# Attention and feed-forward working tiles moved into phase-scoped SBUF pools, with the next layer's value projection moved to the start of that layer

A Trainium2 kernel in Tile, reviewed for correctness before it was run.

## The reference

~~~python
import math
import jax, jax.numpy as jnp
from jax import lax
import numpy as np
D_MODEL = 1024
BATCH = 1
SEQ = 512
DEPTH = 2
HEAD_DIM = 64
A_HEADS = 6
A_PAIRS = ((128, 1), (512, 4), (2048, 16))
B_HEADS = 4
B_QK_DIM = 32
B_V_DIM = 2 * B_QK_DIM
C_HEADS = 6
C_Q_LORA = 256
C_KV_LORA = 128
C_NOPE = 64
C_ROPE = 32
C_V = 64
ROPE_THETA = 10000.0
MIX_WIDTH = (A_HEADS + B_HEADS + C_HEADS) * HEAD_DIM
A_COLS = 3 * A_HEADS * HEAD_DIM
B_COLS = B_HEADS * (2 * 2 * B_QK_DIM + B_V_DIM)
C_COLS = C_Q_LORA + C_KV_LORA + C_ROPE
IN_COLS = A_COLS + B_COLS + C_COLS
NUM_BUCKETS = 32
MAX_DISTANCE = 2048
BIAS_HEADS = A_HEADS + B_HEADS
FF_DIM = -(-8 * D_MODEL // (3 * 256)) * 256
Q_BLOCK = 128
DEEPNORM_ALPHA = (2 * DEPTH) ** 0.25
DEEPNORM_BETA = (8 * DEPTH) ** -0.25
LN_EPS = 1e-5
LATENT_EPS = 1e-6
SUBLN_EPS = 1e-5
kernel_name = "hybrid_dilated_diff_mla_deepnorm"
def layer_norm(x, g, b):
    xf = x.astype(jnp.float32)
    mu = jnp.mean(xf, axis=-1, keepdims=True)
    var = jnp.mean(jnp.square(xf - mu), axis=-1, keepdims=True)
    return ((xf - mu) * lax.rsqrt(var + LN_EPS) * g + b).astype(x.dtype)
def rms_norm(x, g, eps):
    xf = x.astype(jnp.float32)
    return (xf * lax.rsqrt(jnp.mean(xf * xf, axis=-1, keepdims=True) + eps) * g).astype(x.dtype)
def t5_bucket(dist):
    max_exact = NUM_BUCKETS // 2
    d = jnp.maximum(dist, 0)
    df = jnp.maximum(d, 1).astype(jnp.float32)
    large = max_exact + (jnp.log(df / max_exact) / math.log(MAX_DISTANCE / max_exact)
                         * (NUM_BUCKETS - max_exact)).astype(jnp.int32)
    large = jnp.minimum(large, NUM_BUCKETS - 1)
    return jnp.where(d < max_exact, d, large)
def apply_rope(x):
    S, half = x.shape[1], x.shape[-1] // 2
    inv = ROPE_THETA ** (-jnp.arange(half, dtype=jnp.float32) / half)
    ang = jnp.arange(S, dtype=jnp.float32)[:, None] * inv[None, :]
    cos, sin = jnp.cos(ang)[None, :, None, :], jnp.sin(ang)[None, :, None, :]
    xf = x.astype(jnp.float32)
    x1, x2 = xf[..., :half], xf[..., half:]
    return jnp.concatenate([x1 * cos - x2 * sin, x2 * cos + x1 * sin], axis=-1).astype(x.dtype)
def dilated_pair(q, k, v, bias_tab, window, dil):
    Bn, S, H, Dh = q.shape
    blk = window // dil
    L = S // dil
    nb = -(-L // blk)
    pad = nb * blk - L
    def to_blocks(a):
        a = a.reshape(Bn, L, dil, H, Dh)
        a = jnp.pad(a, ((0, 0), (0, pad), (0, 0), (0, 0), (0, 0)))
        return a.reshape(Bn, nb, blk, dil, H, Dh)
    def with_prev(a):
        prev = jnp.pad(a, ((0, 0), (1, 0), (0, 0), (0, 0), (0, 0), (0, 0)))[:, :nb]
        return jnp.concatenate([prev, a], axis=2)
    qb = to_blocks(q)
    kb = with_prev(to_blocks(k))
    vb = with_prev(to_blocks(v))
    rel = jnp.arange(blk)[:, None] + blk - jnp.arange(2 * blk)[None, :]
    band = (rel >= 0) & (rel <= blk)
    not_first = (jnp.arange(nb)[:, None, None] > 0) | (jnp.arange(2 * blk)[None, None, :] >= blk)
    mask = band[None] & not_first
    bias = bias_tab[t5_bucket(rel * dil)].astype(jnp.float32).transpose(2, 0, 1)
    s = jnp.einsum('bnqrhd,bnkrhd->bnrhqk', qb, kb).astype(jnp.float32) * (Dh ** -0.5) + bias
    s = jnp.where(mask[None, :, None, None], s, -jnp.inf)
    lse = jax.nn.logsumexp(s, axis=-1)
    p = jnp.exp(s - lse[..., None]).astype(v.dtype)
    o = jnp.einsum('bnrhqk,bnkrhd->bnqrhd', p, vb)
    o = o.reshape(Bn, nb * blk, dil, H, Dh)[:, :L].reshape(Bn, S, H, Dh)
    lse = lse.transpose(0, 1, 4, 2, 3).reshape(Bn, nb * blk, dil, H)[:, :L].reshape(Bn, S, H)
    return o, lse
def dilated_mixture(q, k, v, bias_tab):
    outs, lses = [], []
    for window, dil in A_PAIRS:
        o, lse = dilated_pair(q, k, v, bias_tab, window, dil)
        outs.append(o)
        lses.append(lse)
    w = jax.nn.softmax(jnp.stack(lses, axis=0), axis=0)
    o = jnp.sum(w[..., None] * jnp.stack(outs, axis=0).astype(jnp.float32), axis=0)
    return o.astype(q.dtype)
def sweep_query_blocks(block_fn, n_pos):
    o = lax.map(block_fn, jnp.arange(n_pos // Q_BLOCK))
    o = jnp.moveaxis(o, 0, 1)
    return o.reshape((o.shape[0], n_pos) + o.shape[3:])
def diff_attention(q1, q2, k1, k2, v, lam, bias_tab):
    S = q1.shape[1]
    scale = q1.shape[-1] ** -0.5
    kpos = jnp.arange(S)
    def block(i):
        start = i * Q_BLOCK
        sl = lambda a: lax.dynamic_slice_in_dim(a, start, Q_BLOCK, axis=1)
        rel = (start + jnp.arange(Q_BLOCK))[:, None] - kpos[None, :]
        causal = rel >= 0
        bias = bias_tab[t5_bucket(rel)].astype(jnp.float32).transpose(2, 0, 1)
        def probs(q, k):
            s = jnp.einsum('bqhd,bkhd->bhqk', sl(q), k).astype(jnp.float32) * scale + bias
            return jax.nn.softmax(jnp.where(causal, s, -jnp.inf), axis=-1)
        a = probs(q1, k1) - lam * probs(q2, k2)
        return jnp.einsum('bhqk,bkhd->bqhd', a.astype(v.dtype), v)
    return sweep_query_blocks(block, S)
def causal_attention(q, k, v):
    S = q.shape[1]
    scale = q.shape[-1] ** -0.5
    kpos = jnp.arange(S)
    def block(i):
        start = i * Q_BLOCK
        qs = lax.dynamic_slice_in_dim(q, start, Q_BLOCK, axis=1)
        causal = (start + jnp.arange(Q_BLOCK))[:, None] >= kpos[None, :]
        s = jnp.einsum('bqhd,bkhd->bhqk', qs, k).astype(jnp.float32) * scale
        p = jax.nn.softmax(jnp.where(causal, s, -jnp.inf), axis=-1)
        return jnp.einsum('bhqk,bkhd->bqhd', p.astype(v.dtype), v)
    return sweep_query_blocks(block, S)
def hybrid_layer(x, layer_idx, rel_bias, w_in, q_norm_g, kv_norm_g, w_uq, w_ukv,
                 diff_lambda, subln_g, w_o, ln1_g, ln1_b, ln2_g, ln2_b, w_gate, w_up, w_down):
    Bn, S, _ = x.shape
    proj = x @ w_in
    a_in, b_in, c_in = jnp.split(proj, [A_COLS, A_COLS + B_COLS], axis=-1)
    a = a_in.reshape(Bn, S, 3, A_HEADS, HEAD_DIM)
    o_a = dilated_mixture(a[:, :, 0], a[:, :, 1], a[:, :, 2], rel_bias[:, :A_HEADS])
    qk_cols = B_HEADS * 2 * B_QK_DIM
    bq = b_in[..., :qk_cols].reshape(Bn, S, B_HEADS, 2, B_QK_DIM)
    bk = b_in[..., qk_cols:2 * qk_cols].reshape(Bn, S, B_HEADS, 2, B_QK_DIM)
    bv = b_in[..., 2 * qk_cols:].reshape(Bn, S, B_HEADS, B_V_DIM)
    lam_init = 0.8 - 0.6 * math.exp(-0.3 * layer_idx)
    lf = diff_lambda.astype(jnp.float32)
    lam = jnp.exp(jnp.sum(lf[0] * lf[1])) - jnp.exp(jnp.sum(lf[2] * lf[3])) + lam_init
    o_b = diff_attention(bq[..., 0, :], bq[..., 1, :], bk[..., 0, :], bk[..., 1, :], bv, lam,
                         rel_bias[:, A_HEADS:])
    o_b = (rms_norm(o_b, subln_g, SUBLN_EPS) * (1.0 - lam_init)).astype(x.dtype)
    c_q, c_kv, k_r = jnp.split(c_in, [C_Q_LORA, C_Q_LORA + C_KV_LORA], axis=-1)
    q = (rms_norm(c_q, q_norm_g, LATENT_EPS) @ w_uq).reshape(Bn, S, C_HEADS, C_NOPE + C_ROPE)
    kv = (rms_norm(c_kv, kv_norm_g, LATENT_EPS) @ w_ukv).reshape(Bn, S, C_HEADS, C_NOPE + C_V)
    q_c = jnp.concatenate([q[..., :C_NOPE], apply_rope(q[..., C_NOPE:])], axis=-1)
    k_rope = apply_rope(k_r[:, :, None, :])
    k_c = jnp.concatenate([kv[..., :C_NOPE],
                           jnp.broadcast_to(k_rope, (Bn, S, C_HEADS, C_ROPE))], axis=-1)
    o_c = causal_attention(q_c, k_c, kv[..., C_NOPE:])
    heads = jnp.concatenate([o_a.reshape(Bn, S, -1), o_b.reshape(Bn, S, -1),
                             o_c.reshape(Bn, S, -1)], axis=-1)
    h = layer_norm(DEEPNORM_ALPHA * x + heads @ w_o, ln1_g, ln1_b)
    ffn = (jax.nn.silu(h @ w_gate) * (h @ w_up)) @ w_down
    return layer_norm(DEEPNORM_ALPHA * h + ffn, ln2_g, ln2_b)
def setup_inputs(seed: int = 0) -> dict:
    key = jax.random.key(seed)
    ks = jax.random.split(key, 20)
    f32 = jnp.float32
    nrm = lambda k, shape, scale: jax.random.normal(k, shape, f32) * scale
    return {
        "x": nrm(ks[0], (BATCH, SEQ, D_MODEL), 1.0),
        "rel_bias": nrm(ks[1], (NUM_BUCKETS, BIAS_HEADS), 0.5),
        "w_in": nrm(ks[2], (DEPTH, D_MODEL, IN_COLS), D_MODEL ** -0.5),
        "q_norm_g": 1.0 + nrm(ks[3], (DEPTH, C_Q_LORA), 0.05),
        "kv_norm_g": 1.0 + nrm(ks[4], (DEPTH, C_KV_LORA), 0.05),
        "w_uq": nrm(ks[5], (DEPTH, C_Q_LORA, C_HEADS * (C_NOPE + C_ROPE)), C_Q_LORA ** -0.5),
        "w_ukv": nrm(ks[6], (DEPTH, C_KV_LORA, C_HEADS * (C_NOPE + C_V)), C_KV_LORA ** -0.5),
        "diff_lambda": nrm(ks[7], (DEPTH, 4, B_QK_DIM), 0.1),
        "subln_g": 1.0 + nrm(ks[8], (DEPTH, B_V_DIM), 0.05),
        "w_o": nrm(ks[9], (DEPTH, MIX_WIDTH, D_MODEL), MIX_WIDTH ** -0.5 * DEEPNORM_BETA),
        "ln1_g": 1.0 + nrm(ks[10], (DEPTH, D_MODEL), 0.05),
        "ln1_b": nrm(ks[11], (DEPTH, D_MODEL), 0.02),
        "ln2_g": 1.0 + nrm(ks[12], (DEPTH, D_MODEL), 0.05),
        "ln2_b": nrm(ks[13], (DEPTH, D_MODEL), 0.02),
        "w_gate": nrm(ks[14], (DEPTH, D_MODEL, FF_DIM), D_MODEL ** -0.5),
        "w_up": nrm(ks[15], (DEPTH, D_MODEL, FF_DIM), D_MODEL ** -0.5),
        "w_down": nrm(ks[16], (DEPTH, FF_DIM, D_MODEL), FF_DIM ** -0.5 * DEEPNORM_BETA),
    }
def reference(x, rel_bias, w_in, q_norm_g, kv_norm_g, w_uq, w_ukv, diff_lambda, subln_g, w_o,
              ln1_g, ln1_b, ln2_g, ln2_b, w_gate, w_up, w_down):
    for l in range(DEPTH):
        x = hybrid_layer(x, l, rel_bias, w_in[l], q_norm_g[l], kv_norm_g[l], w_uq[l], w_ukv[l],
                         diff_lambda[l], subln_g[l], w_o[l], ln1_g[l], ln1_b[l], ln2_g[l], ln2_b[l],
                         w_gate[l], w_up[l], w_down[l])
    return x
_drawn_inputs = setup_inputs
def setup_inputs(seed=0):
    import zlib
    import numpy as np
    out = dict(_drawn_inputs(seed))
    spreads = {}
    factors = {'q_norm_g': 8.0, 'kv_norm_g': 8.0, 'diff_lambda': 5.035, 'subln_g': 5.611}
    for name, (base, spread) in spreads.items():
        noise = np.random.default_rng([zlib.crc32(name.encode()), seed]).standard_normal(out[name].shape)
        drawn = base * np.exp(spread * noise) if base else spread * noise
        out[name] = __import__('jax').numpy.asarray(drawn.astype(out[name].dtype))
    for name, factor in factors.items():
        out[name] = (out[name] * factor).astype(out[name].dtype)
    return out
~~~

## The kernel before

This version passed the check below.

~~~python
import math
from contextlib import ExitStack
from functools import partial
import concourse.bass as bass
import concourse.tile as tile
from concourse import mybir
from concourse._compat import with_exitstack
F32 = mybir.dt.float32
F32R = mybir.dt.float32r
AF = mybir.ActivationFunctionType
ALU = mybir.AluOpType
PSUM = bass.MemoryType.PSUM
P = 128
S = 512
D = 1024
L = 2
NTB = S // P
FF = 2816
NFF = FF // P
ALPHA = (2 * L) ** 0.25
LN_EPS = 1e-5
LATENT_EPS = 1e-6
SUBLN_EPS = 1e-5
A_SCALE = 0.125
B_SCALE = 32 ** -0.5
C_SCALE = 96 ** -0.5
NEG = -3.0e38
WARM = 2
CHUNKS = {"wva": 768, "wa": 1024, "wvb": 1024, "wb": 1024, "wc": 832, "wu": 768, "woa": 768, "wo": 1024,
          "wgu": 1024, "wd": 1024}
STEPS = [("VA QA0 AH0 QA1 QA2 AH1 AH2 AH3 AH4 AH5 QB0 VB QB1 BH0 BH1 CI BN0 W0 CT BH2 W1 BH3 CV W2 BN1 "
          "CH0 CH1 CH2 CH3 CH4 W3 W4 CH5 W5 WC").split(),
         ("VA QA0 QA1 AH0 QA2 AH1 QB0 AH2 AH3 AH4 VB AH5 BH0 BH1 QB1 BH2 CI BN0 W0 W1 BH3 W2 CT CV BN1 "
          "CH0 CH1 CH2 CH3 CH4 W3 CH5 W4 W5 WC").split()]
BUFS = {"x": 4, "hd": 10, "v": 4, "vb": 4, "qk": 13, "e1": 3, "e2": 2, "e3": 2, "e4": 2, "m": 4, "pt": 5, "pu": 2, "bias": 4,
        "sm": 35, "sc": 35, "sr": 8, "st": 37}
PB = {"acc": 3, "pv": 1, "s": 2, "tp": 2}
ACTS = "qk qk qk e4 bias qk bias qk qk m qk e4 bias qk hd qk qk hd qk m e4 qk".split()
ENG = {"wva": "g", "wa": "g", "wvb": "v", "wb": "g", "wc": "v", "wu": "g", "woa": "g", "wo": "g", "wgu0": "v",
       "wgu1": "v", "hA": "v", "hB": "g", "hC": "g", "qC": "g", "latq": "s", "latkv": "s"}
EARLY = 4
WCB = "acc acc acc acc pv acc acc pv".split()
CUTS = [[576, 512, 704, 960], [512, 896, 576, 1024]]
PRIO = {"AH2": 70, "QB0": -30, "AH4": -60, "QA2": -120, "W3": 1000, "QB1": -100, "BH1": 1160, "CH2": 270,
        "AH5": 130, "AH0": -60, "QA0": 30, "VB": -70, "BH2": 30, "W1": 100, "BN1": -460, "QA1": 30, "AH1": 30,
        "BH3": 40, "CH4": -130, "W2": 60, "W0": -130, "CV": -300}
BANKS = [tag for tag, n in PB.items() for _ in range(n)]
@with_exitstack
def hybrid_decoder(ctx: ExitStack, tc: tile.TileContext, I, out):
    nc = tc.nc
    v, sc, gp, pe = nc.vector, nc.scalar, nc.gpsimd, nc.tensor
    const = ctx.enter_context(tc.tile_pool(name="const", bufs=1))
    wp = ctx.enter_context(tc.tile_pool(name="wp", bufs=1))
    sb = ctx.enter_context(tc.tile_pool(name="sb", bufs=1))
    ps = ctx.enter_context(tc.tile_pool(name="ps", bufs=1, space=PSUM))
    cnt = [0]
    def on(key):
        return {"v": v, "g": gp, "s": sc}[ENG.get(key, "v")]
    def nm(s):
        cnt[0] += 1
        return f"{s}_{cnt[0]}"
    def T(tag, shape, dt=F32):
        return sb.tile(shape, dt, tag=tag, name=nm(tag), bufs=BUFS[tag])
    def bank(tag):
        return ps.tile([P, 512], F32, tag="ps_" + tag, name=nm("ps" + tag), bufs=PB[tag])
    ident = const.tile([P, P], F32, name="ident")
    res = const.tile([P, NTB, D], F32, name="res")
    rope = const.tile([P, NTB, 64], F32, name="rope")
    pair = const.tile([P, 2], F32, name="pair")
    small = const.tile([P, L, 4], F32, name="small")
    mhalf = const.tile([P, 8], F32, name="mhalf")
    neglam = const.tile([P, L], F32, name="neglam")
    subg = const.tile([P, L], F32, name="subg")
    def parts(steps, l):
        n = {"VA": [("wva", i) for i in range(4)], "VB": [("wvb", i) for i in range(2)],
             "CI": [("wc", i) for i in range(4)], "CV": [("wu", i) for i in range(3)],
             "WC": [("wo", i) for i in range(2, 5)]}
        n.update({f"QA{p}": [("wa", 2 * p), ("wa", 2 * p + 1)] for p in range(3)})
        n.update({f"QB{p}": [("wb", 2 * p), ("wb", 2 * p + 1)] for p in range(2)})
        n.update({f"W{c}": [("woa", c)] for c in range(4)})
        n.update({f"W{c}": [("wo", c - 4)] for c in range(4, 6)})
        return [(name, l, i) for step in steps for name, i in n.get(step, ())]
    order = []
    for l in range(L):
        order += parts(STEPS[l], l)
        order += [("wgu", l, i) for i in range(2 * NFF)]
        order += [("wd", l, i) for i in range(NFF)]
    place = {key: n for n, key in enumerate(order)}
    ready, loads = {}, {}
    state = {"prepped": 0}
    DEPTH = 5
    def prep_one():
        n = state["prepped"]
        if n >= len(order):
            return
        state["prepped"] += 1
        name, l, i = order[n]
        w = CHUNKS[name]
        raw = wp.tile([P, 1024], F32, tag="raw", name=nm("raw"), bufs=2)
        loads[name, l, i] = nc.sync.dma_start(raw[:, :w], I[name][l, i])
        if name == "wva" and i < 2:
            hi, lo = ([T("qk", [P, 384], F32R) for _ in range(2)] for _ in range(2))
            for a in range(2):
                split(hi[a], lo[a], raw[:, a * 384:(a + 1) * 384])
            ready[n] = (hi, lo)
            return
        hi = wp.tile([P, 1024], F32R, tag="whi", name=nm("whi"), bufs=DEPTH)
        lo = wp.tile([P, 1024], F32R, tag="wlo", name=nm("wlo"), bufs=DEPTH)
        eng = on(f"wgu{i // 4}" if name == "wgu" else name) if n >= 6 else v
        scale = small[:, l, i:i + 1] if name == "wu" else None
        if scale is not None and eng is gp:
            v.tensor_scalar(raw[:, :w], raw[:, :w], scale, None, op0=ALU.mult)
            scale = None
        split(hi[:, :w], lo[:, :w], raw[:, :w], scale, eng)
        ready[n] = (hi, lo)
    def prep_until(key):
        while state["prepped"] <= place[key]:
            prep_one()
        return place[key]
    def chunks(*keys):
        first = min(place[k] for k in keys)
        while state["prepped"] < min(first + DEPTH, len(order)):
            prep_one()
        return [ready[place[k]] for k in keys]
    def split(hi, lo, src, scale=None, eng=v):
        if scale is None:
            sc.activation(hi, src, AF.Copy)
            eng.tensor_tensor(lo, src, hi.bitcast(F32), op=ALU.subtract)
        else:
            sc.activation(hi, src, AF.Copy, scale=scale)
            v.scalar_tensor_tensor(lo, src, scale, hi.bitcast(F32), op0=ALU.mult, op1=ALU.subtract)
    def mm3(o, a, b, first, last):
        (ah, al), (bh, bl) = a, b
        pe.matmul(o, ah, bh, start=first, stop=False)
        pe.matmul(o, ah, bl, start=False, stop=False)
        pe.matmul(o, al, bh, start=False, stop=last)
    X = {}
    def xt(k, lo, hi):
        return tuple(X[s][k // 4][:, k % 4, lo:hi] for s in ("h", "l"))
    def new_x():
        X["h"] = [T("x", [P, 4, S], F32R) for _ in range(2)]
        X["l"] = [T("x", [P, 4, S], F32R) for _ in range(2)]
    def project(o, key, lo=0, hi=S):
        (wh, wl), = chunks(key)
        for k in range(8):
            w = (wh[:, k * P:(k + 1) * P], wl[:, k * P:(k + 1) * P])
            mm3(o, w, xt(k, lo, hi), k == 0, k == 7)
    zero = T("m", [P, S])
    v.memset(zero, 0.0)
    warm = bank("s")
    for _ in range(WARM):
        pe.matmul(warm, zero[:, :P], zero, start=True, stop=True)
    new_x()
    first_v = [bank(t) for t in ("tp", "tp", "pv", "s")]
    for k in range(8):
        raw = T("hd", [P, S])
        nc.sync.dma_start(raw, I["xT"][k])
        split(X["h"][k // 4][:, k % 4, :], X["l"][k // 4][:, k % 4, :], raw)
        raw = T("qk", [P, 384])
        last_load = nc.sync.dma_start(raw, I["wva"][0, k // 2, :, (k % 2) * 384:(k % 2) * 384 + 384])
        if k % 2 == 0:
            ring = [wp.tile([P, 1024], F32R, tag=t, name=nm(t), bufs=DEPTH) for t in ("whi", "wlo")]
        w = tuple(a[:, (k % 2) * 384:(k % 2) * 384 + 384] for a in ring)
        split(*w, raw)
        for tb in range(NTB):
            mm3(first_v[tb][:, :384], xt(k, tb * P, tb * P + P), w, k == 0, k == 7)
    state["prepped"] = 4
    prep_until(("wa", 0, 1))
    nc.sync.dma_start(ident, I["ident"])
    nc.sync.dma_start(small, I["small"])
    nc.sync.dma_start(rope, I["rope"])
    nc.sync.dma_start(pair, I["pair"])
    v.memset(mhalf, -0.5)
    for l in range(L):
        lam_init = 0.8 - 0.6 * math.exp(-0.3 * l)
        t = T("m", [P, 2, 32])
        dl = T("m", [P, 128])
        nc.sync.dma_start(dl, I["lam"][l])
        dl = dl.rearrange("p (a b c) -> p a b c", a=2, b=2)
        v.tensor_tensor(t, dl[:, :, 0, :], dl[:, :, 1, :], op=ALU.mult)
        e = T("st", [P, 2])
        v.reduce_sum(e, t, axis=mybir.AxisListType.X)
        e2 = T("st", [P, 2])
        sc.activation(e2, e, AF.Exp)
        e3 = T("st", [P, 1])
        v.tensor_tensor(e3, e2[:, 1:2], e2[:, 0:1], op=ALU.subtract)
        v.tensor_scalar(neglam[:, l:l + 1], e3, -lam_init, None, op0=ALU.add)
        v.tensor_scalar(subg[:, l:l + 1], small[:, l, 3:4], 1.0 - lam_init, None, op0=ALU.mult)
    def softmax_block(q, k, bias, i):
        w = (i + 1) * P
        s = bank("s")
        if isinstance(q, tuple):
            mm3(s[:, :w], tuple(a[:, i * P:(i + 1) * P] for a in q), tuple(a[:, :w] for a in k), True, True)
        else:
            for n, kn in enumerate(k):
                pe.matmul(s[:, :w], q[:, i * P:(i + 1) * P], kn[:, :w], start=n == 0, stop=n == len(k) - 1)
        e = T(f"e{i + 1}", [P, w])
        m, den, rden = (T("sm", [P, 1]) for _ in range(3))
        v.tensor_tensor_reduce(out=e, in0=s[:, :w], in1=bias[:, S - w:], op0=ALU.add, op1=ALU.min,
                               scale=-1.0, scalar=-NEG, accum_out=m)
        sc.activation(e, e, AF.Exp, bias=m, scale=-1.0, accum_out=den)
        v.reciprocal(rden, den)
        return e, rden
    def softmax_map(q, k, bias):
        es = []
        for i in range(NTB):
            e, rden = softmax_block(q, k, bias, i)
            gp.tensor_scalar(e, e, rden, 1.0, op0=ALU.mult, op1=ALU.mult)
            es.append(e)
        return es
    def transposed(es):
        at = {0: (0, 0), 1: (1, 0), 3: (1, 384), 2: (2, 0)}
        width = (512, 512, 256)
        banks = []
        for n in range(3):
            b = bank("tp")
            for j in range(NTB):
                if at[j][0] == n:
                    for i in range(j, NTB):
                        c = at[j][1] + (i - j) * P
                        pe.transpose(b[:, c:c + P], es[i][:, j * P:(j + 1) * P], ident)
            hi, lo = (T("pt" if n < 2 else "pu", [P, width[n]], F32R) for _ in range(2))
            split(hi, lo, b[:, :width[n]])
            banks.append((hi, lo))
        return [tuple(a[:, at[j][1]:at[j][1] + S - j * P] for a in banks[at[j][0]]) for j in range(NTB)]
    def value_tile(acc, n=6, tag="v"):
        t = T(tag, [P, n // 2, 256], F32R)
        src = acc[:, :64 * n].rearrange("p (a s d) -> p a s d", s=2, d=64)
        halves = t.rearrange("p a (s d) -> p a s d", d=64)
        split(halves[:, :, 0::3, :], halves[:, :, 1:3, :], src)
        return t
    def value_tiles(n, chunk, width, blocks=range(NTB)):
        per = 8 // len(chunk)
        vt = []
        for tb in blocks:
            acc = bank("acc")
            for k in range(8):
                w = tuple(a[k % per] if isinstance(a, list) else a[:, (k % per) * width:(k % per + 1) * width]
                          for a in chunk[k // per])
                mm3(acc[:, :width], xt(k, tb * P, tb * P + P), w, k == 0, k == 7)
            vt.append(value_tile(acc, n, "vb" if n == 4 else "v"))
        return vt
    def qk_tile(key, scale):
        acc = bank("acc")
        project(acc, key)
        hi, lo = (T("qk", [P, S], F32R) for _ in range(2))
        split(hi, lo, acc, scale)
        return hi, lo
    def load(src, tag="bias"):
        b = T(tag, [P, S])
        nc.sync.dma_start(b, src)
        return b
    def heads_out(o, eng=v):
        hi, lo = (T("hd", [P, S], F32R) for _ in range(2))
        split(hi, lo, o, eng=eng)
        return hi, lo
    def layer_norm(tb, total, g, b, cut=512):
        r = res[:, tb, :]
        mean, var, rstd, shift = (T("st", [P, 1]) for _ in range(4))
        v.tensor_scalar(mean, total[:, 0:1], total[:, 1:2], -1.0 / D, op0=ALU.add, op1=ALU.mult)
        square = T("st", [P, 1])
        sc.activation(T("e4", [P, D], mybir.dt.bfloat16), r, AF.Square, bias=mean, accum_out=square)
        v.tensor_scalar(var, square, 1.0 / D, LN_EPS, op0=ALU.mult, op1=ALU.add)
        gp.tensor_tensor(rstd, var, mhalf[:, 0:1], op=ALU.pow)
        v.tensor_tensor(shift, mean, rstd, op=ALU.mult)
        c = r[:, 512:]
        sc.activation(c, c, AF.Identity, bias=shift, scale=rstd)
        c = r[:, :512]
        v.scalar_tensor_tensor(c, c, mean, g[0], op0=ALU.add, op1=ALU.mult)
        v.scalar_tensor_tensor(c, c, rstd, b[0], op0=ALU.mult, op1=ALU.add)
        for eng, lo, hi in ((gp, cut, D), (v, 512, cut)):
            if lo < hi:
                c = r[:, lo:hi]
                eng.tensor_tensor(c, c, g[1][:, lo - 512:hi - 512], op=ALU.mult)
                eng.tensor_tensor(c, c, b[1][:, lo - 512:hi - 512], op=ALU.add)
    def last_norm(tb, stats, g, b):
        mv, var, rstd = T("st", [P, 2]), T("st", [P, 1]), T("st", [P, 1])
        v.bn_aggr(mv, stats)
        v.tensor_scalar(var, mv[:, 1:2], LN_EPS, None, op0=ALU.add)
        gp.tensor_tensor(rstd, var, mhalf[:, 0:1], op=ALU.pow)
        halves = [res[:, tb, h * 512:(h + 1) * 512] for h in range(2)]
        for h in range(2):
            v.scalar_tensor_tensor(halves[h], halves[h], mv[:, 0:1], g[h], op0=ALU.subtract, op1=ALU.mult)
        c = halves[1][:, 256:]
        sc.activation(c, c, AF.Copy, scale=rstd)
        gp.tensor_tensor(c, c, b[1][:, 256:], op=ALU.add)
        v.scalar_tensor_tensor(halves[0], halves[0], rstd, b[0], op0=ALU.mult, op1=ALU.add)
        c = halves[1][:, :256]
        v.scalar_tensor_tensor(c, c, rstd, b[1][:, :256], op0=ALU.mult, op1=ALU.add)
    def to_x(tb, tag):
        for h in range(2):
            b = bank(tag)
            for a in range(4):
                c = h * 4 + a
                pe.transpose(b[:, a * P:(a + 1) * P], res[:, tb, c * P:(c + 1) * P], ident)
            src = b.rearrange("p (a t) -> p a t", a=4)
            split(X["h"][h][:, :, tb * P:(tb + 1) * P], X["l"][h][:, :, tb * P:(tb + 1) * P], src)
    def load_ln(l, which, tag):
        got = []
        for what in ("g", "b"):
            t = I["ln"]
            for h in range(2):
                row = ((l * 2 + which) * 2 + (what == "b")) * D + h * 512
                got.append(load(bass.AP(tensor=t.tensor, offset=t.offset + row, ap=[[0, P], [1, 512]]), tag))
        return got[:2], got[2:]
    for l in range(L):
        heads, vt, qk, memo = {}, {}, {}, {}
        def residual(lo, hi, tb, acc, first, total=None):
            r = res[:, tb, lo:hi]
            v.scalar_tensor_tensor(r, r, ALPHA if first else 1.0, acc, op0=ALU.mult, op1=ALU.add, accum_out=total)
        def output_share(c):
            (wh, wl), = chunks(("woa", l, c) if c < 4 else ("wo", l, c - 4))
            ks, n, lo = (range(0, 3), 256, c * 256) if c < 4 else (range(3, 5), 512, (c - 4) * 512)
            for tb in range(NTB):
                acc = bank("acc")[:, :n]
                for a, k in enumerate(ks):
                    w = (wh[:, a * n:(a + 1) * n], wl[:, a * n:(a + 1) * n])
                    mm3(acc, tuple(t[:, tb * P:(tb + 1) * P] for t in heads[k]), w, a == 0, k == ks[-1])
                residual(lo, lo + n, tb, acc, c < 4)
        def output_rest():
            wo = chunks(*[("wo", l, c) for c in range(2, 5)])
            g1 = load_ln(l, 0, "qk")
            new_x()
            accs = {}
            def part(u, ns):
                tb, half = divmod(u, 2)
                if u not in accs:
                    accs[u] = bank(WCB[u])
                for n in ns:
                    mm3(accs[u], tuple(a[:, tb * P:(tb + 1) * P] for a in heads[5 + n]),
                        tuple(a[:, half * 512:(half + 1) * 512] for a in wo[n]), n == 0, n == 2)
            for u in range(EARLY):
                part(u, (0, 1))
            for tb in range(NTB):
                total = T("st", [P, 2])
                for half in range(2):
                    u = 2 * tb + half
                    part(u, (2,) if u < EARLY else range(3))
                    residual(half * 512, half * 512 + 512, tb, accs[u], False, total[:, half:half + 1])
                layer_norm(tb, total, *g1, cut=CUTS[0][tb])
                to_x(tb, "tp")
        def values_a():
            vt["A"] = [value_tile(b) for b in first_v] if l == 0 else next_v
        def values_b():
            vt["B"] = value_tiles(4, chunks(*[("wvb", l, i) for i in range(2)]), 256)
            if l == 0:
                with tc.issue_after(loads[order[state["prepped"] - 1]].ins):
                    nc.sync.dma_start(res, I["x"].rearrange("(t p) d -> p t d", p=P))
        def queries(mixer, p):
            name, scale = ("wa", A_SCALE) if mixer == "A" else ("wb", B_SCALE)
            q, k = qk_tile((name, l, 2 * p), scale), qk_tile((name, l, 2 * p + 1), None)
            n, heights, stacks = {"A": (2, 64, ((0, 1), (0, 1), (1, 0))),
                                  "B": (4, 32, ((0, 1, 0, 1), (0, 0, 1, 1)))}[mixer]
            for m in range(n - 1, -1, -1):
                tiles = [T("qk", [P, S], F32R) for _ in stacks]
                for i, (t, which) in enumerate(zip(tiles, stacks)):
                    for g, w in enumerate(which):
                        nc.sync.dma_start(t[heights * g:heights * (g + 1)].bitcast(F32),
                                          (k if i else q)[w][heights * m:heights * (m + 1)].bitcast(F32))
                qk[mixer, p, m] = tiles
        def weighted(mixer, h, pT):
            p, s = h // 2, h % 2
            acc = bank("pv")
            for j in range(NTB):
                va = vt[mixer][j][:, p, 128 * s:128 * s + 128]
                for n, part in enumerate(pT[j]):
                    pe.matmul(acc[:, j * P:], va, part, start=j + n == 0, stop=j + n == NTB)
            if s:
                memo[mixer, p] = T("hd", [P, S])
            o = memo[mixer, p]
            mine, other = slice(64 * s, 64 * s + 64), slice(64 - 64 * s, 128 - 64 * s)
            sc.activation(o[mine], acc[other], AF.Copy)
            v.tensor_tensor(o[mine], o[mine], acc[mine], op=ALU.add)
            return o
        def head_a(h):
            p, s = h // 2, h % 2
            if h == 1:
                memo["lnc"] = load(I["lnc"], "m")
            q, *k = qk["A", p, s]
            b = load(I["bias"][h])
            gp.tensor_tensor(b, b, memo["lnc"], op=ALU.add)
            es = softmax_map(q, k, b)
            o = weighted("A", h, transposed(es))
            if s == 0:
                heads[p] = heads_out(o, on("hA"))
        def head_b(h):
            p, s = h // 2, h % 2
            b = load(I["bias"][6 + h])
            es = []
            for i in range(NTB):
                (q1, *k1), (q2, *k2) = qk["B", p, 2 * s], qk["B", p, 2 * s + 1]
                e, r1 = softmax_block(q1, k1, b, i)
                e2, r2 = softmax_block(q2, k2, b, i)
                gp.tensor_scalar(e2, e2, r2, neglam[:, l:l + 1], op0=ALU.mult, op1=ALU.mult)
                v.scalar_tensor_tensor(e, e, r1, e2, op0=ALU.mult, op1=ALU.add)
                es.append(e)
            weighted("B", h, transposed(es))
        def norm_b(p):
            o, sq = memo["B", p], T("hd", [P, S])
            sc.activation(sq, o, AF.Square)
            ss = bank("pv")
            for i in range(NTB):
                pe.matmul(ss[:, 2 * i:2 * i + 2], sq[:, i * P:(i + 1) * P], pair, start=True, stop=True)
            ms, rstd = T("st", [P, 8]), T("st", [P, 8])
            v.tensor_scalar(ms, ss[:, 0:8], 1.0 / 64.0, SUBLN_EPS, op0=ALU.mult, op1=ALU.add)
            gp.tensor_tensor(rstd, ms, mhalf, op=ALU.pow)
            wide = T("hd", [P, S])
            v.tensor_copy(wide.rearrange("p (a d) -> p a d", d=64), rstd.unsqueeze(2).to_broadcast([P, 8, 64]))
            b = bank("pv")
            for i in range(NTB):
                pe.transpose(b[:, i * P:(i + 1) * P], wide[:, i * P:(i + 1) * P], ident)
            v.scalar_tensor_tensor(o, o, subg[:, l:l + 1], b, op0=ALU.mult, op1=ALU.mult)
            heads[3 + p] = heads_out(o, on("hB"))
        def latents():
            wc = chunks(*[("wc", l, i) for i in range(4)])
            memo["c"] = []
            for tb in range(NTB):
                acc = bank("acc")
                for k in range(8):
                    w = tuple(a[:, (k % 2) * 416:(k % 2) * 416 + 416] for a in wc[k // 2])
                    mm3(acc[:, :416], xt(k, tb * P, tb * P + P), w, k == 0, k == 7)
                junk, c = T("m", [P, 384]), T("m", [P, 512])
                ss, ep, rstd = (T("sc", [P, 2]) for _ in range(3))
                for n, (lo, hi) in enumerate(((0, 256), (256, 384))):
                    sc.activation(junk[:, lo:hi], acc[:, lo:hi], AF.Square, accum_out=ss[:, n:n + 1])
                    v.tensor_scalar(ep[:, n:n + 1], ss[:, n:n + 1], 1.0 / (hi - lo), LATENT_EPS,
                                    op0=ALU.mult, op1=ALU.add)
                gp.tensor_tensor(rstd, ep, mhalf[:, 0:2], op=ALU.pow)
                for n, (lo, hi) in enumerate(((0, 256), (256, 384))):
                    if on(("latq", "latkv")[n]) is sc:
                        sc.activation(c[:, lo:hi], acc[:, lo:hi], AF.Copy, scale=rstd[:, n:n + 1])
                    else:
                        v.tensor_scalar(c[:, lo:hi], acc[:, lo:hi], rstd[:, n:n + 1], None, op0=ALU.mult)
                t1, t2 = T("sr", [P, 32]), T("sr", [P, 32])
                v.tensor_tensor(t1, acc[:, 384:416], rope[:, tb, 0:32], op=ALU.mult)
                v.tensor_tensor(t2[:, 0:16], acc[:, 400:416], rope[:, tb, 32:48], op=ALU.mult)
                v.tensor_tensor(t2[:, 16:32], acc[:, 384:400], rope[:, tb, 48:64], op=ALU.mult)
                for r in range(4):
                    gp.tensor_tensor(c[:, 384 + 32 * r:416 + 32 * r], t1, t2, op=ALU.add)
                memo["c"].append(c)
        def latents_t():
            cT = [T("x", [P, 4, S], F32R) for _ in range(2)]
            for tb, c in enumerate(memo["c"]):
                b = bank("acc")
                for a in range(4):
                    pe.transpose(b[:, a * P:(a + 1) * P], c[:, a * P:(a + 1) * P], ident)
                split(*(t[:, :, tb * P:(tb + 1) * P] for t in cT), b.rearrange("p (a t) -> p a t", a=4))
            memo["cT"] = cT
        def values_c():
            memo["wu"] = chunks(*[("wu", l, i) for i in range(3)])
            memo["mask"] = load(I["cmask"])
            memo["cs"] = [load(I["cs"][:, s, :]) for s in range(2)]
            vt["C"] = []
            for tb in range(NTB):
                acc = bank("acc")
                mm3(acc[:, :384], tuple(a[:, 2, tb * P:tb * P + P] for a in memo["cT"]),
                    tuple(a[:, 384:768] for a in memo["wu"][2]), True, True)
                vt["C"].append(value_tile(acc))
        def head_c(h):
            p, s = h // 2, h % 2
            cT, wu = memo["cT"], memo["wu"]
            if s:
                memo["kn"] = bank("acc")
                mm3(memo["kn"], tuple(a[:, p * P:(p + 1) * P] for a in wu[2]), tuple(a[:, 2, :] for a in cT),
                    True, True)
            n, r = slice(64 * s, 64 * s + 64), slice(64 - 64 * s, 128 - 64 * s)
            if p == 0:
                memo["k", s] = tuple(T("qk", [P, S], F32R) for _ in range(2))
                for a, k in enumerate(memo["k", s]):
                    gp.tensor_scalar(k[r], cT[a][r, 3, :], 1.0, 1.0, op0=ALU.mult, op1=ALU.mult)
            k = memo["k", s]
            split(k[0][n], k[1][n], memo["kn"][n])
            qp = bank("acc")
            for a in range(2):
                mm3(qp, tuple(t[:, h * P:(h + 1) * P] for t in wu[a]), tuple(t[:, a, :] for t in cT), a == 0, a == 1)
            qf = T("m", [P, S])
            v.tensor_tensor(qf, qp, memo["cs"][s], op=ALU.mult)
            q = tuple(T("qk", [P, S], F32R) for _ in range(2))
            split(*q, qf, eng=on("qC"))
            if h == 4:
                last_head(q, k)
                return
            es = softmax_map(q, k, memo["mask"])
            o = weighted("C", h, transposed(es))
            if h == 5:
                heads[7] = tuple(T("hd", [P, S], F32R) for _ in range(2))
                split(*(a[64:] for a in heads[7]), o[64:], eng=gp)
            elif s == 0:
                heads[5 + p] = heads_out(o, on("hC"))
        def last_head(q, k):
            acc, o = bank("pv"), memo["C", 2]
            for i in range(NTB):
                e, rden = softmax_block(q, k, memo["mask"], i)
                gp.tensor_scalar(e, e, rden, 1.0, op0=ALU.mult, op1=ALU.mult)
                w, t = (i + 1) * P, slice(i * P, (i + 1) * P)
                b = bank("tp")
                for j in range(i + 1):
                    pe.transpose(b[:, j * P:(j + 1) * P], e[:, j * P:(j + 1) * P], ident)
                parts = tuple(T("pt", [P, w], F32R) for _ in range(2))
                split(*parts, b[:, :w])
                for j in range(i + 1):
                    for n, part in enumerate(parts):
                        pe.matmul(acc[:, t], vt["C"][j][:, 2, :128], part[:, j * P:(j + 1) * P],
                                  start=j + n == 0, stop=j + n == i + 1)
                sc.activation(o[:64, t], acc[64:, t], AF.Copy)
                v.tensor_tensor(o[:64, t], o[:64, t], acc[:64, t], op=ALU.add)
                split(*(a[:64, t] for a in heads[7]), o[:64, t])
        steps = {"VA": values_a, "VB": values_b, "CI": latents, "CT": latents_t, "CV": values_c, "WC": output_rest}
        steps.update({f"QA{p}": partial(queries, "A", p) for p in range(3)})
        steps.update({f"QB{p}": partial(queries, "B", p) for p in range(2)})
        steps.update({f"AH{h}": partial(head_a, h ^ 1) for h in range(6)})
        steps.update({f"BH{h}": partial(head_b, h ^ 1) for h in range(4)})
        steps.update({f"CH{h}": partial(head_c, h ^ 1) for h in range(6)})
        steps.update({f"BN{p}": partial(norm_b, p) for p in range(2)})
        steps.update({f"W{c}": partial(output_share, c) for c in range(6)})
        for step in STEPS[l]:
            tc.cur_priority -= PRIO.get(step, 0)
            steps[step]()
            tc.cur_priority += PRIO.get(step, 0)
        act = []
        tags = ACTS
        def swiglu(m, gps, ups):
            s = T("m", [P, S])
            sc.activation(s, gps, AF.Silu)
            a = T(tags[m], [P, S])
            v.tensor_tensor(a, ups, s, op=ALU.mult)
            act.append(a)
        first = [bank(t) for t in BANKS[:4]]
        for lo in (0, 256):
            for n in range(4):
                project(first[n][:, lo:lo + 256], ("wgu", l, n), lo, lo + 256)
        for m in range(2):
            swiglu(m, first[2 * m], first[2 * m + 1])
        for m in range(2, NFF):
            gps, ups = bank("acc"), bank("acc")
            project(gps, ("wgu", l, 2 * m))
            project(ups, ("wgu", l, 2 * m + 1))
            swiglu(m, gps, ups)
        LAST = 3 if l + 1 < L else 5
        banks = [bank(t) for t in BANKS]
        def act_split(k):
            hi, lo = (T("hd", [P, S], F32R) for _ in range(2))
            split(hi, lo, act[k])
            return hi, lo
        def down(k, a, w, tb, half, first, last):
            mm3(banks[2 * tb + half], tuple(x[:, tb * P:(tb + 1) * P] for x in a),
                tuple(x[:, half * 512:(half + 1) * 512] for x in w), first, last)
        for k in range(NFF - LAST):
            w, = chunks(("wd", l, k))
            a = act_split(k)
            for tb in range(NTB):
                for half in range(2):
                    down(k, a, w, tb, half, k == 0, False)
        ks = range(NFF - LAST, NFF)
        ws = chunks(*[("wd", l, k) for k in ks])
        acts = [act_split(k) for k in ks]
        g2 = load_ln(l, 1, "pt")
        if l + 1 < L:
            wva = [ready[prep_until(("wva", l + 1, i))] for i in range(4)]
            next_v = []
        for tb in range(NTB):
            total = T("st", [P, 2])
            final = l + 1 == L and tb == NTB - 1
            stats = T("st", [P, 2, 6]) if final else None
            for half in range(2):
                for n, k in enumerate(ks):
                    down(k, acts[n], ws[n], tb, half, False, n == LAST - 1)
                r = res[:, tb, half * 512:(half + 1) * 512]
                v.scalar_tensor_tensor(r, r, ALPHA, banks[2 * tb + half], op0=ALU.mult, op1=ALU.add,
                                       accum_out=total[:, half:half + 1])
                if final:
                    v.bn_stats(stats[:, half, :], r)
            if final:
                last_norm(tb, stats, *g2)
            else:
                layer_norm(tb, total, *g2, cut=CUTS[1][tb])
            if l + 1 < L:
                if tb == 0:
                    new_x()
                to_x(tb, "acc")
                next_v += value_tiles(6, wva, 384, [tb])
            else:
                for half in range(2):
                    c = slice(half * 512, (half + 1) * 512)
                    nc.sync.dma_start(out[tb * P:(tb + 1) * P, c], res[:, tb, c])
def _bucket(dist):
    import numpy as np
    d = np.maximum(dist, 0)
    df = np.maximum(d, 1).astype(np.float32)
    large = 16 + (np.log(df / np.float32(16)) / np.float32(math.log(128.0)) * np.float32(16)).astype(np.int32)
    return np.where(d < 16, d, np.minimum(large, 31))
def _layout(inp):
    import numpy as np
    f = {k: np.asarray(a) for k, a in inp.items()}
    out = {}
    x = f["x"].reshape(S, D)
    out["x"] = x
    out["xT"] = x.T.reshape(8, P, S)
    def cols(w, width):
        n = w.shape[2] // width
        return w.reshape(L, w.shape[1] // P, P, n, width).transpose(0, 3, 2, 1, 4).reshape(L, n, P, -1)
    def ksplit(w, n):
        return w.reshape(L, n, -1, P, w.shape[2]).transpose(0, 1, 3, 2, 4).reshape(L, n, P, -1)
    w_in = f["w_in"]
    qa = cols(w_in[:, :, 0:384], P)
    ka = cols(w_in[:, :, 384:768], P)
    out["wa"] = np.stack([qa, ka], 2).reshape(L, 6, P, 1024)
    out["wva"] = ksplit(w_in[:, :, 768:1152], 4)
    qb = cols(w_in[:, :, 1152:1408], P)
    kb = cols(w_in[:, :, 1408:1664], P)
    out["wb"] = np.stack([qb, kb], 2).reshape(L, 4, P, 1024)
    out["wvb"] = ksplit(w_in[:, :, 1664:1920], 2)
    out["wc"] = ksplit(w_in[:, :, 1920:2336], 4)
    uq = f["w_uq"].reshape(L, 256, 6, 96)
    nope, r1, r2 = uq[..., :64], uq[..., 64:80], uq[..., 80:96]
    even = np.concatenate([nope, r1, r2, r2, r1], -1)
    odd = np.concatenate([r1, r2, r2, r1, nope], -1)
    heads = [even[:, :, h] if h % 2 == 0 else odd[:, :, h] for h in range(6)]
    uq = np.concatenate(heads, -1).reshape(L, 2, P, 768)
    ukv = f["w_ukv"].reshape(L, P, 6, 128)
    ukv = np.concatenate([ukv[..., :64].reshape(L, P, 384), ukv[..., 64:].reshape(L, P, 384)], -1)
    out["wu"] = np.concatenate([uq, ukv[:, None]], 1)
    wo = f["w_o"].reshape(L, 8, P, D)
    out["woa"] = wo[:, :3].reshape(L, 3, P, 4, 256).transpose(0, 3, 2, 1, 4).reshape(L, 4, P, 768)
    wob = wo[:, 3:5].reshape(L, 2, P, 2, 512).transpose(0, 3, 2, 1, 4).reshape(L, 2, P, D)
    out["wo"] = np.concatenate([wob, wo[:, 5:]], 1)
    out["wgu"] = np.stack([cols(f["w_gate"], P), cols(f["w_up"], P)], 2).reshape(L, 2 * NFF, P, 1024)
    out["wd"] = f["w_down"].reshape(L, NFF, P, D)
    out["ln"] = np.stack([np.stack([f["ln1_g"], f["ln1_b"]], 1), np.stack([f["ln2_g"], f["ln2_b"]], 1)], 1)
    small = np.empty((P, L, 4), f["x"].dtype)
    for l in range(L):
        small[:, l, 0:2] = f["q_norm_g"][l].reshape(2, P).T
        small[:, l, 2] = f["kv_norm_g"][l]
        small[:, l, 3] = np.tile(f["subln_g"][l], 2)
    out["small"] = small
    out["lam"] = np.broadcast_to(f["diff_lambda"].reshape(L, 1, 128), (L, P, 128))
    dist = np.arange(P)[:, None] + 384 - np.arange(S)[None, :]
    count = (dist <= 128).astype(np.int32) + (dist % 4 == 0) + (dist % 16 == 0)
    count = np.where(dist >= 0, count, 0)
    table = f["rel_bias"][_bucket(dist)]
    bias = np.empty((10, P, S), table.dtype)
    for h in range(10):
        keep = count > 0 if h < 6 else dist >= 0
        bias[h] = np.where(keep, table[:, :, h], np.float32(NEG))
    out["bias"] = bias
    out["lnc"] = np.log(np.maximum(count, 1)).astype(np.float32)
    out["cmask"] = np.where(dist >= 0, 0.0, NEG).astype(np.float32)
    inv = np.float32(10000.0) ** (-np.arange(16, dtype=np.float32) / np.float32(16))
    ang = (np.arange(S, dtype=np.float32)[:, None] * inv[None, :]).astype(np.float64)
    cos, sin = np.cos(ang), np.sin(ang)
    rope = np.concatenate([cos, cos, -sin, sin], 1).astype(np.float32)
    out["rope"] = rope.reshape(NTB, P, 64).transpose(1, 0, 2)
    rot = np.concatenate([cos, cos, -sin, sin], 1).T * C_SCALE
    flat = np.full((64, S), C_SCALE)
    out["cs"] = np.stack([np.concatenate([flat, rot]), np.concatenate([rot, flat])], 1).astype(np.float32)
    out["ident"] = np.eye(P, dtype=np.float32)
    out["pair"] = np.kron(np.eye(2), np.ones((64, 1))).astype(np.float32)
    return {k: np.ascontiguousarray(a) for k, a in out.items()}
def kernel(**inputs):
    import concourse.bacc as _bacc
    from concourse.bass_utils import run_bass_kernel_spmd as _run
    arrays = {f"in_{k}": a for k, a in _layout(inputs).items()}
    nc = _bacc.Bacc("TRN2", target_bir_lowering=False, num_devices=1)
    aps = {k[3:]: nc.dram_tensor(k, a.shape, mybir.dt.from_np(a.dtype), kind="ExternalInput").ap()
           for k, a in arrays.items()}
    out = nc.dram_tensor("out_0", (S, D), F32, kind="ExternalOutput").ap()
    with tile.TileContext(nc, schedule_with_timeline_sim=True) as tc:
        hybrid_decoder(tc, aps, out)
    r = _run(nc, [arrays], core_ids=[0])
    return r.results[0]["out_0"].reshape(1, S, D)
~~~

## The change

The attention phase and the feed-forward phase of a layer are never live together, so their working tiles can take turns in the same SBUF bytes. The change opens pool "A" for attention and pool "F" for the feed-forward, with per-tile reuse waits between them. Activations, SwiGLU scratch, split activations and norm parameters get their own tags instead of borrowing attention slots. The value projection of layer 1 moves behind the opening of the second "A" pool, because its tiles live there, and weight prefetch is stopped short of that point.

~~~diff
--- before.py
+++ after.py
@@ -51,17 +51,27 @@
     v, sc, gp, pe = nc.vector, nc.scalar, nc.gpsimd, nc.tensor
     const = ctx.enter_context(tc.tile_pool(name="const", bufs=1))
     wp = ctx.enter_context(tc.tile_pool(name="wp", bufs=1))
     sb = ctx.enter_context(tc.tile_pool(name="sb", bufs=1))
+    now = {}
+    OF_A = ("hd", "v", "vb", "qk", "e1", "e2", "e3", "m", "pt", "pu", "bias", "sm", "sc", "sr")
+    FB = {"a": 22, "fm": 4, "fh": 10, "ln": 4}
     ps = ctx.enter_context(tc.tile_pool(name="ps", bufs=1, space=PSUM))
     cnt = [0]
     def on(key):
         return {"v": v, "g": gp, "s": sc}[ENG.get(key, "v")]
     def nm(s):
         cnt[0] += 1
         return f"{s}_{cnt[0]}"
     def T(tag, shape, dt=F32):
-        return sb.tile(shape, dt, tag=tag, name=nm(tag), bufs=BUFS[tag])
+        if tag in FB:
+            return now["F"].tile(shape, dt, tag=tag, name=nm(tag), bufs=FB[tag])
+        return (now["A"] if tag in OF_A else sb).tile(shape, dt, tag=tag, name=nm(tag), bufs=BUFS[tag])
+    def scope(name):
+        now[name] = now["stack"] = tc.alloc_tile_pool(name=name + str(cnt[0]), bufs=1, reuse_waits="tile")
+    def close():
+        now["stack"].release()
+    scope("A")
     def bank(tag):
         return ps.tile([P, 512], F32, tag="ps_" + tag, name=nm("ps" + tag), bufs=PB[tag])
     ident = const.tile([P, P], F32, name="ident")
     res = const.tile([P, NTB, D], F32, name="res")
@@ -118,9 +128,10 @@
             prep_one()
         return place[key]
     def chunks(*keys):
         first = min(place[k] for k in keys)
-        while state["prepped"] < min(first + DEPTH, len(order)):
+        limit = len(order) if keys[0][0] != "wd" or keys[0][1] + 1 == L else place["wva", keys[0][1] + 1, 0]
+        while state["prepped"] < min(first + DEPTH, limit):
             prep_one()
         return [ready[place[k]] for k in keys]
     def split(hi, lo, src, scale=None, eng=v):
         if scale is None:
@@ -303,8 +314,16 @@
                 row = ((l * 2 + which) * 2 + (what == "b")) * D + h * 512
                 got.append(load(bass.AP(tensor=t.tensor, offset=t.offset + row, ap=[[0, P], [1, 512]]), tag))
         return got[:2], got[2:]
     for l in range(L):
+        if l:
+            close()
+            scope("A")
+            tc.cur_priority -= 400
+            wva = [ready[prep_until(("wva", l, i))] for i in range(4)]
+            for tb in range(NTB):
+                next_v += value_tiles(6, wva, 384, [tb])
+            tc.cur_priority += 400
         heads, vt, qk, memo = {}, {}, {}, {}
         def residual(lo, hi, tb, acc, first, total=None):
             r = res[:, tb, lo:hi]
             v.scalar_tensor_tensor(r, r, ALPHA if first else 1.0, acc, op0=ALU.mult, op1=ALU.add, accum_out=total)
@@ -516,14 +535,16 @@
         for step in STEPS[l]:
             tc.cur_priority -= PRIO.get(step, 0)
             steps[step]()
             tc.cur_priority += PRIO.get(step, 0)
+        close()
+        scope("F")
         act = []
         tags = ACTS
         def swiglu(m, gps, ups):
-            s = T("m", [P, S])
+            s = T("fm", [P, S])
             sc.activation(s, gps, AF.Silu)
-            a = T(tags[m], [P, S])
+            a = T("a", [P, S])
             v.tensor_tensor(a, ups, s, op=ALU.mult)
             act.append(a)
         first = [bank(t) for t in BANKS[:4]]
         for lo in (0, 256):
@@ -538,9 +559,9 @@
             swiglu(m, gps, ups)
         LAST = 3 if l + 1 < L else 5
         banks = [bank(t) for t in BANKS]
         def act_split(k):
-            hi, lo = (T("hd", [P, S], F32R) for _ in range(2))
+            hi, lo = (T("fh", [P, S], F32R) for _ in range(2))
             split(hi, lo, act[k])
             return hi, lo
         def down(k, a, w, tb, half, first, last):
             mm3(banks[2 * tb + half], tuple(x[:, tb * P:(tb + 1) * P] for x in a),
@@ -553,11 +574,10 @@
                     down(k, a, w, tb, half, k == 0, False)
         ks = range(NFF - LAST, NFF)
         ws = chunks(*[("wd", l, k) for k in ks])
         acts = [act_split(k) for k in ks]
-        g2 = load_ln(l, 1, "pt")
+        g2 = load_ln(l, 1, "ln")
         if l + 1 < L:
-            wva = [ready[prep_until(("wva", l + 1, i))] for i in range(4)]
             next_v = []
         for tb in range(NTB):
             total = T("st", [P, 2])
             final = l + 1 == L and tb == NTB - 1
@@ -577,13 +597,13 @@
             if l + 1 < L:
                 if tb == 0:
                     new_x()
                 to_x(tb, "acc")
-                next_v += value_tiles(6, wva, 384, [tb])
             else:
                 for half in range(2):
                     c = slice(half * 512, (half + 1) * 512)
                     nc.sync.dma_start(out[tb * P:(tb + 1) * P, c], res[:, tb, c])
+    close()
 def _bucket(dist):
     import numpy as np
     d = np.maximum(dist, 0)
     df = np.maximum(d, 1).astype(np.float32)
~~~

## The check

The check is the build for the chip, then a run in the instruction-level simulator with its race detector on. The run must end, and the outputs must be finite and agree with the reference within bounds. The ways it can end:

A. it passes
B. a data race: two accesses to the same memory (SBUF, PSUM or DRAM) that nothing orders, a PSUM bank conflict among them
C. a semaphore race: a wait that different increments can meet, or an increment or clear that is not ordered with a wait and can change what the wait sees
D. deadlock or hang: instructions wait on each other for ever, whether the build finds the cycle, the simulator stops, or the run times out
E. NaN or inf turns up in an output or on the way
F. wrong values: finite, but they differ from the reference by more than the check allows
G. a read of memory that was never written or still holds another tile's data, or an access out of bounds
H. the build refuses the kernel: no space, an operand or instruction that the hardware rules do not allow, or a check of the builder such as low-precision accumulation
I. the chip stops the program with an error

## The review, before the run

**Tiles used outside their pool's life (highest risk).** `close()` releases the current pool, so the thing to check is that no A tile is touched in the feed-forward and no F tile after it.
- The feed-forward takes `fm`, `a`, `fh` and `ln` from F. It takes `x`, `e4` and `st` from `sb`, which stays open; those three are exactly the tags missing from `OF_A`.
- `output_rest` reads `heads` and its `qk` norm parameters before the first `close()`.
- After F closes, `act`, `acts` and `g2` are not used again.
- `next_v` is empty at that moment and is filled from the new A pool.

**Prefetch across the boundary.** `prep_one` allocates `T("qk", [P, 384], F32R)` for `wva` 0 and 1, which would hit a released pool if it ran during layer 0's feed-forward.
- The last `wd` call there starts at k=19, and 19+5=24 would reach two `wva` chunks. The new `limit` stops at `place["wva", 1, 0]`, after `wd` 21.
- The last `wgu` call reaches only `wd` 3. Layer 1's `wd` has nothing after it.
- At the top of layer 1, `prepped` equals that place, so `prep_until` loads exactly `wva` 0 to 3.

**Space.** Bytes per partition:
- `const` is about 18,080 and `wp` is 49,152.
- `sb` is now 32,768 + 4,096 + 2,368 = 39,232.
- A is 106,176.
- The sum, about 212,640, equals the old total and sits just under the about 208 KiB that the Trainium skill's SBUF page leaves after the descriptor scratch.
- F is (22+4+10+4) × 2,048 = 81,920, so it fits where A was.
- Margin is small, but every slot is already a multiple of 32.

**Slot counts in F.** 22 `a` tiles hold all of `act`. `acts` needs 2×LAST `fh` tiles: 6 in layer 0 and 10 in layer 1, against 10. `load_ln` needs 4 `ln`, against 4. `fm` rotates with 4.

**Slot counts in the second A.** The two list-form `wva` chunks hold 8 of 13 `qk` until the values finish. `wva` 2 and 3 take 2 of 5 `whi`/`wlo`. QA0 and QA1 then ask for more than 13 `qk` in code order, but AH0 frees three without needing QA1, as in the earlier version.

**Cycles.** F tiles wait only for A tiles of the same layer. The second A's tiles wait only for F tiles and, on the bytes above F, for tiles of the first A. No F instruction depends on the later A pool. The lowered `cur_priority` cannot overtake tag order: `raw`, `whi` and `acc` for the value projection still come after the `wd` and `to_x` tiles.

**PSUM.** All eight `banks` are held, then `to_x(tb, "acc")` reuses the three `acc` banks as residuals drain. The four value accumulators now follow all eight `to_x` tiles instead of interleaving. Each is drained by `value_tile`, so three slots suffice. Accumulation flags and bank use are unchanged.

**Data order.** The value matmuls read `X`, which `to_x` wrote for all four blocks; these are tracked tile accesses. The chunk layout (`per` = 2, list or slice) is unchanged.

**Numerics and initialisation.** The same operations run on the same operands. `fm`, `a`, `fh` and `ln` are each written in full before being read.

**Pool nesting.** Each scope is the newest SBUF pool when released, names differ through `cnt[0]`, and the final `close()` precedes the outer contexts' exit.

**Least trusted place.** `tc.alloc_tile_pool(..., reuse_waits="tile")` with `release()`. Old and new tiles have different sizes, so one new tile can cover several old slots. A is larger than F, so some bytes of the second A were last used by the first A. Correctness rests on Tile tracking every overlapped tile, DMA accesses included. No line of the kernel contradicts that, and Tile generates all such waits elsewhere.

A 77%, B 5%, C 1%, D 6%, E 1%, F 2%, G 3%, H 4%, I 1%.

Forecast: A

## The result

The version passed the check.

## An earlier try

An earlier version of this change deadlocked:

~~~text
DeadlockException: Deadlock detected!
Tile whi_1388_6046 (needed by I-6048, InstActivation from kernel.py::137) is waiting for a slot of tag 'whi' of pool 'wp' (bufs=5); all of that tag's slots are held by whi_1324_5687, whi_1327_5693, whi_1379_6028, whi_1382_6034, whi_1385_6040.
Tile raw_1396_6085 (needed by I-6086, InstDMACopy from kernel.py::110) is waiting for a slot of tag 'raw' of pool 'wp' (bufs=2); all of that tag's slots are held by raw_1387_6044, raw_1390_6050.
Tile psacc_1375_5997 (needed by I-5998, InstMatmult from kernel.py::144) is waiting for a slot of tag 'ps_acc' of pool 'ps' (bufs=3); all of that tag's slots are held by psacc_1369_5913, psacc_1371_5941, psacc_1373_5969.
If the tiles on a line above must be live at the same time, raise bufs= for their tag or give some of them another tag.
  line 686, in kernel: with tile.TileContext(nc, schedule_with_timeline_sim=True) as tc:
~~~

From that version to this one:

~~~diff
--- before.py
+++ after.py
@@ -54,7 +54,7 @@
     sb = ctx.enter_context(tc.tile_pool(name="sb", bufs=1))
     now = {}
     OF_A = ("hd", "v", "vb", "qk", "e1", "e2", "e3", "m", "pt", "pu", "bias", "sm", "sc", "sr")
-    FB = {"a": 22, "fm": 4, "fh": 10, "ln": 4, "wv": 8}
+    FB = {"a": 22, "fm": 4, "fh": 10, "ln": 4}
     ps = ctx.enter_context(tc.tile_pool(name="ps", bufs=1, space=PSUM))
     cnt = [0]
     def on(key):
@@ -109,7 +109,7 @@
         raw = wp.tile([P, 1024], F32, tag="raw", name=nm("raw"), bufs=2)
         loads[name, l, i] = nc.sync.dma_start(raw[:, :w], I[name][l, i])
         if name == "wva" and i < 2:
-            hi, lo = ([T("wv", [P, 384], F32R) for _ in range(2)] for _ in range(2))
+            hi, lo = ([T("qk", [P, 384], F32R) for _ in range(2)] for _ in range(2))
             for a in range(2):
                 split(hi[a], lo[a], raw[:, a * 384:(a + 1) * 384])
             ready[n] = (hi, lo)
@@ -129,7 +129,8 @@
         return place[key]
     def chunks(*keys):
         first = min(place[k] for k in keys)
-        while state["prepped"] < min(first + DEPTH, len(order)):
+        limit = len(order) if keys[0][0] != "wd" or keys[0][1] + 1 == L else place["wva", keys[0][1] + 1, 0]
+        while state["prepped"] < min(first + DEPTH, limit):
             prep_one()
         return [ready[place[k]] for k in keys]
     def split(hi, lo, src, scale=None, eng=v):
@@ -318,6 +319,7 @@
             close()
             scope("A")
             tc.cur_priority -= 400
+            wva = [ready[prep_until(("wva", l, i))] for i in range(4)]
             for tb in range(NTB):
                 next_v += value_tiles(6, wva, 384, [tb])
             tc.cur_priority += 400
@@ -575,7 +577,6 @@
         acts = [act_split(k) for k in ks]
         g2 = load_ln(l, 1, "ln")
         if l + 1 < L:
-            wva = [ready[prep_until(("wva", l + 1, i))] for i in range(4)]
             next_v = []
         for tb in range(NTB):
             total = T("st", [P, 2])
~~~

## Why

**No F tile is read after F closes.** At the top of layer 1 the code runs `close()`, `scope("A")`, then `wva = [ready[prep_until(("wva", l, i))] for i in range(4)]`, then the value blocks. The first two `wva` chunks are taken with `T("qk", [P, 384], F32R)`, so they live in the new A pool; chunks 2 and 3 live in `wp`. The other operand, `X`, is in `sb`. The feed-forward's `a`, `fm`, `fh` and `ln` tiles have all their accesses in layer 0's feed-forward code. A tile of the new A that waits for them therefore waits only for earlier work.

**The earlier try had one crossing.** There the first two chunks were `wv` tiles, and `wv` stood in `FB`, so they belonged to F. They were prepared in the feed-forward and read by the value matmuls after `close()`.

The names in its message can be counted. Each value block takes an accumulator and then a value tile, so names advance by two. psacc_1369, 1371, 1373 and 1375 are blocks 0 to 3, and name 1377 is QA0's accumulator. Five weight chunks follow, with `whi` names 1379, 1382, 1385, 1388 and 1391.

In code order blocks 0, 1 and 2 come first and hold all three `acc` slots; block 3 comes later and waits for one. The three can be freed only by `value_tile`, which writes `v` tiles in the new A. If such a `v` tile lies over a `wv` tile, it must wait until block 3 has read `wv`, and block 3 waits for `acc`. That closes the cycle.

The other two lines fit as consequences. Chunks `wva` 2 and 3 (whi_1324, whi_1327) and three `wa` chunks hold the five `whi` slots, ahead of whi_1388 in code order. The two `raw` tiles named wait to be split into whi_1388 and the next one, so raw_1396 behind them gets no slot.

**Prefetch stops at the boundary.** The new `limit` ends layer 0's `wd` prefetch at `place["wva", 1, 0]`. Without it, the call for `wd` 18 would prepare up to 23 chunks counted from `wd` 0, one of them a `wva` chunk, and the call starting at 19 would prepare a second. Both would ask for `qk` tiles while `now["A"]` is the released pool. That variant was not run.

**Slots and space.** The feed-forward makes 22 `a` tiles, holds at most 10 `fh` in the last step of layer 1, and takes 4 `ln`; `FB` gives exactly these. A is 106,176 bytes per partition and F is 81,920, so F fits in A's place. The total stays at about 212,640, and the build accepted it.

**Values.** The same operations run on the same operands, and the value blocks still follow the `to_x` writes they read.

**Not settled.** The message names no `v` or `wv` tile, and no addresses are printed, so the overlap is inferred from the pools and the counts. The edits that cured the deadlock came together; no run separates the move of the chunks from `limit`. How `reuse_waits="tile"` forms its waits is not shown; the pass with the race detector on shows only that they sufficed here. What the 400 steps of priority contribute was not run apart.

## On a chip

No chip run is shown. The pass covers the simulated schedule, while on the chip the reused bytes depend on every wait across the A and F pools, DMA loads such as `bias` and `ln` included; the Trainium skill's DMA page says a transfer has landed only at the full semaphore count. Whether the generated waits use that count everywhere is not printed.

## The review in hindsight

The forecast was right. The deciding step was the pool-life check, "no F tile after it", with "No F instruction depends on the later A pool". That is the very condition the earlier try broke with its `wv` tiles. The prefetch count against `limit` was the second sound step, and the space sum held.

One step is thinner than it reads: "Each is drained by `value_tile`, so three slots suffice." Draining needs a `v` tile in the reused bytes, so three `acc` slots suffice only if those bytes can be freed without the fourth block. The earlier try shows three slots failing in just that place. The review's separate paragraph on cycles supplies the missing condition, but the two are not tied together.

Its least trusted place, per-tile reuse waits, was the right one. The printed code could not settle how they work; the run showed they were enough here.

## What to carry to other kernels

When pools take turns in the same bytes, list every tile whose last reader comes after its pool's release, weights prepared ahead included. Such a tile can close a cycle with the new pool's first outputs when a small set of accumulators sits between them. Check also how far each prefetch call reaches, since a lookahead can allocate from a pool that is not open at that point. Read a slot deadlock by counting names in code order: here the accumulator line pointed to the inferred root, and the weight lines fit as consequences.
